# A change to a kernel

A Trainium2 kernel in Tile. Each change is traced through the code before it is run; then its result is given, and at the end why.

## The inputs

From the reference program:

~~~python
D_MODEL = 1024
BATCH = 1
SEQ = 256
DEPTH = 2
N_MIXERS = 2
PLE_DIM = 256
FFN_HIDDEN = ((8 * D_MODEL // 3 + 255) // 256) * 256
DA_HEADS = 8
DA_HEAD_DIM = D_MODEL // (2 * DA_HEADS)
Q_BLOCK = 128
NA_HEADS = 16
NA_HEAD_DIM = D_MODEL // NA_HEADS
GRID_W = 64
NA_KR = 8
NA_KC = 16
NORM_EPS = 1e-6
SUBLN_EPS = 1e-5
N_HEADS = 16
HEAD_DIM = D_MODEL // N_HEADS
HD = N_HEADS * HEAD_DIM
D_FF = ((8 * D_MODEL + 3 * 256 - 1) // (3 * 256)) * 256
BLOCK_Q = 128
N_A = DEPTH // 2
N_B = DEPTH - N_A
EPS = 1e-6
_drawn_inputs = setup_inputs
def setup_inputs(seed=0):
    out = dict(first_inputs(seed))
    for name, value in second_inputs(seed + 1).items():
        if name != "x":
            out[name + "_2"] = value
    return out
def setup_inputs(seed=0):
    import zlib
    import numpy as np
    out = dict(_drawn_inputs(seed))
    spreads = {}
    factors = {'norm_ple': 5.791,
     'da_lambda_k1': 8.0,
     'da_lambda_q2': 8.0,
     'na_b_qkv': 3.836,
     'attn_norm_g_2': 2.789,
     'shared_norm_g_2': 3.397,
     'shared_b_f_2': 5.372,
     'shared_k_norm_g_2': 8.0,
     'fox_q_norm_g_2': 8.0,
     'ple_norm_g_2': 8.0}
    for name, (base, spread) in spreads.items():
        noise = np.random.default_rng([zlib.crc32(name.encode()), seed]).standard_normal(out[name].shape)
        drawn = base * np.exp(spread * noise) if base else spread * noise
        out[name] = __import__('jax').numpy.asarray(drawn.astype(out[name].dtype))
    for name, factor in factors.items():
        out[name] = (out[name] * factor).astype(out[name].dtype)
    return out
~~~

## The kernel

This version passes the check below. Parts that the changes do not touch are left out, as marked.

~~~python
# ... lines 1 to 6 stand in the diff
from concourse.masks import make_identity
from concourse._compat import with_exitstack
F32 = mybir.dt.float32
F32R = mybir.dt.float32r
AF = mybir.ActivationFunctionType
ALU = mybir.AluOpType
AX = mybir.AxisListType
P = 128
S = 256
D = 1024
# ... lines 17 to 22 stand in the diff
BIG = 3.4e38
NEG = -1e30
LAM_INIT = 0.8 - 0.6 * math.exp(-0.3 * 0)
G_MIX, G_FFN, G_PLE, G_FIN = (0, 8), (16, 24), (32, 40), 48
G_ATT2, G_SH, G_FFN2, G_PLE2 = (56, 64), 72, (80, 88), (96, 104)
# ... lines 28 to 47 stand in the diff
            nc.scalar.activation(hi, src, AF.Identity, bias=bias),
            nc.vector.scalar_tensor_tensor(out=lo, in0=src, scalar=bias, in1=hi.bitcast(F32),
                                           op0=ALU.add, op1=ALU.subtract),
        )
    if scale is not None:
        return (
            nc.scalar.activation(hi, src, AF.Copy, scale=scale),
            nc.vector.scalar_tensor_tensor(out=lo, in0=src, scalar=scale, in1=hi.bitcast(F32),
                                           op0=ALU.mult, op1=ALU.subtract),
        )
    return (
        nc.scalar.activation(hi, src, AF.Copy),
        nc.vector.tensor_tensor(out=lo, in0=src, in1=hi.bitcast(F32), op=ALU.subtract),
    )
class Weights:
# ... lines 63 to 121 stand in the diff
    specs, C = [], {}
    def gain(i, k0):
        if i is None:
            return None
        def g(k):
            t = C["g_l2"] if i == G_L2 else gc[:, i : i + 8]
            return t[:, k0 + k : k0 + k + 1]
        return g
    def add(ap, cols, k0=0, k1=None, g=None):
        k1 = ap.shape[0] if k1 is None else k1
        for k in range(k0, k1, 4 * P):
            e = min(k1, k + 4 * P)
            specs.append(((e - k) // P, cols[1] - cols[0], [ap[k:e, cols[0] : cols[1]]],
                          gain(g, k // P)))
# ... lines 136 to 139 left out
    g512 = lambda i: (i * CG, i * CG + CG)
# ... lines 141 to 151 left out
        for cg in range(2):
            add(down, g512(cg))
        for cg in range(2):
# ... lines 155 to 162 left out
            wo = a["sb_w_o_2"][0] if i == 0 else a["fox_w_o_2"][0]
            gu = a["ffn_w_gu_2"][i]
            add_tail(wo, a["ple_w_proj_2"][i], (gu, 0), (gu, F), a["ffn_w_d_2"][i],
                     a["ple_w_gate_2"][i], G_FFN2[i], G_PLE2[i])
    def add256(ap, c, g):
        specs.append((8, 256, [ap[:, c : c + 256]], gain(g, 0)))
    for l in range(4):
# ... lines 170 to 191 stand in the diff
    h = []
    for t in range(2):
        ht = cst.tile([P, D], F32, tag=f"h{t}", name=f"h{t}")
        nc.scalar.dma_start(out=ht, in_=a["x"][0, t * P : (t + 1) * P, :])
        h.append(ht)
    gc = cst.tile([P, NG], F32, tag="gc", name="gc")
    nc.sync.dma_start(out=gc, in_=a["gains"])
    lrow = bp.tile([P, 4, 64], F32, tag="bias", name="lrow")
    nc.scalar.dma_start(out=lrow.rearrange("p a b -> p (a b)"),
                        in_=a["lam"].to_broadcast([P, 256]))
    W = Weights(nc, raw, whp, wlp, specs)
# ... lines 203 to 205 left out
    def nm(s):
        cnt[0] += 1
        return f"{s}_{cnt[0]}"
# ... lines 209 to 211 left out
    def utile(tag, shape, dt=F32):
        return up.tile(shape, dt, tag=tag, name=nm(tag), bufs=U_BUFS[tag])
    def pair(tag, shape):
        return utile(tag, shape, F32R), utile(tag, shape, F32R)
    def bank(tag):
        return psp.tile([P, 512], F32, tag=tag, name=nm("ps_" + tag), bufs=PS_BUFS[tag])
# ... lines 218 to 222 left out
    stile = lambda shape, dt=F32: st.tile(shape, dt, tag="st", name=nm("st"))
    small = lambda tag, n=1: sm.tile([P, 8], F32, tag=tag, name=nm(tag))[:, 0:n]
    split_out = functools.partial(split, nc)
    last_pow, last_mm = [None], [None]
    def power(v, n=1):
        return nc.gpsimd.tensor_tensor(out=v, in0=v, in1=mhalf[:, 0:n], op=ALU.pow)
    def norm_x(between=None):
        res = []
        bk = banks(["sc", "sc", "tr", "o"])
        for t in range(2):
            hi, lo = pair("x", [P, DC, P])
            for c4 in range(0, DC, 4):
# ... lines 235 to 238 left out
                for c in range(c4, c4 + 4, XP):
                    last = split_out(
# ... lines 241 to 245 left out
        return res
    def rstd_of(t):
        r = rp.tile([P, 2], F32, tag="rs", name=nm("rs"))
        for cg in range(2):
            nc.scalar.activation(junk, h[t][:, cg * CG : (cg + 1) * CG], AF.Square,
                                 accum_out=r[:, cg : cg + 1])
        r0 = r[:, 0:1]
        nc.gpsimd.tensor_tensor(out=r0, in0=r0, in1=r[:, 1:2], op=ALU.add)
        nc.gpsimd.tensor_scalar(r0, r0, 1.0 / D, EPS, op0=ALU.mult, op1=ALU.add)
# ... lines 255 to 267 stand in the diff
        return tuple(y[:, k0 : k0 + n, t * P : (t + 1) * P] for y in x)
    mm3_banks, mm4_banks = banks(["mm"]), banks(["mm", "mm", "mm", "kt"])
    def project(x, n=CG, bk=mm3_banks, by_t=False):
        w = W.take(2)
        res = [next(bk)[:, 0:n] for _ in range(2)]
        order = [(k, t) for k in range(2) for t in range(2)]
# ... lines 274 to 305 stand in the diff
    def constants():
        def const(tag, n, fill):
            c = cst.tile([P, n], F32, tag=tag, name=tag)
            nc.gpsimd.memset(c, fill)
            return c
        def select(ap, n, base, cm, step, fill):
            nc.gpsimd.affine_select(
                out=ap, in_=ap, pattern=[[step, n]], compare_op=ALU.is_ge, fill=fill, base=base,
# ... lines 314 to 330 left out
        ones = const("ones", P, 1.0)
# ... lines 332 to 342 left out
        sub8 = cst.tile([P, 1], F32, tag="sub8", name="sub8")
# ... lines 344 to 352 left out
        gqk8 = cst.tile([P, 1], F32, tag="gqk8", name="gqk8")
# ... lines 354 to 356 left out
        bfrow = cst.tile([P, NH], F32, tag="bfrow", name="bfrow")
# ... lines 358 to 367 left out
        C.update(ndist=ndist, wmask=wmask, smask=smask, cmask=cmask, ones=ones, tri_le=tri_le, nlam=nlam, sub8=sub8, bq8=bq8, gqk8=gqk8, bfrow=bfrow, rep=rep, g_l2=g_l2)
# ... lines 369 to 371 left out
        b = bp.tile([P, 2, 6, 64], F32, tag="bias", name=nm("nb"))
        for r2 in range(2):
# ... lines 374 to 386 left out
    def evac_each(scale, bias=None):
        def f(r, b, c0):
            for c in range(2):
# ... lines 390 to 392 left out
                else:
                    i = bias[1] + c0 + c
                    nc.scalar.activation(r[:, c], src, AF.Identity, scale=scale,
                                         bias=bias[0][:, i : i + 1])
        return f
    etile = lambda: ep.tile([P, 2, S], F32, tag="e", name=nm("e"))
    attile = lambda: atp.tile([P, 2, S], F32, tag="at", name=nm("at"))
    def scores(q, k):
        bs = [bank("sc"), bank("sc")]
        for t in range(2):
            for j in range(2):
                r0 = 64 * j
# ... lines 405 to 408 left out
    def exp_rows(b, bias, e, mn, ss, scale=-1.0):
        nc.vector.tensor_tensor_reduce(out=e, in0=b, in1=bias, scale=scale, scalar=BIG,
                                       op0=ALU.add, op1=ALU.min, accum_out=mn)
        nc.scalar.activation(e, e, AF.Exp, bias=mn, scale=-1.0, accum_out=ss)
    def diff_chunk(hd, q, k, v, oT):
        slope = 2.0 ** (-(hd + 1))
        bs = scores(q, k)
        es = [etile(), etile()]
        mn, ss, rr, cf = small("mn", 4), small("ss", 4), small("rr", 4), small("cf", 2)
        for t in range(2):
            for m in range(2):
# ... lines 420 to 425 stand in the diff
        nc.vector.scalar_tensor_tensor(out=cf, in0=s2[:, :, 0], scalar=C["nlam"], in1=r2[:, :, 1],
                                       op0=ALU.mult, op1=ALU.mult)
        for t in range(2):
            e = es[t]
            nc.vector.scalar_tensor_tensor(out=e[:, 0], in0=e[:, 1], scalar=cf[:, t : t + 1],
                                           in1=e[:, 0], op0=ALU.mult, op1=ALU.add)
        yield
        bt = bank("tr")
        btv = bt.rearrange("p (k q) -> p k q", k=2)
        for t in range(2):
            for c in range(2):
                nc.tensor.transpose(btv[:, c, t * P : (t + 1) * P],
# ... lines 438 to 462 stand in the diff
        bs = scores(q, k)
        mn, ss, rr = small("mn", 4), small("ss", 4), small("rr", 4)
        es = [etile(), etile()]
        for j in range(2):
            for t in range(2):
                i = 2 * j + t
# ... lines 469 to 474 stand in the diff
                i = 2 * j + t
                nc.vector.tensor_scalar(es[j][:, t], es[j][:, t], rr[:, i : i + 1], None,
                                        op0=ALU.mult)
        yield
        bo = bank("o")
        for j in range(2):
            bt = bank("tr")
            btv = bt.rearrange("p (k q) -> p k q", k=2)
            for t in range(2):
                for c in range(2):
                    nc.tensor.transpose(btv[:, c, t * P : (t + 1) * P],
# ... lines 486 to 498 stand in the diff
            b = bank("sc")
            nc.tensor.matmul(b[:, 0:P], qj[:, 0:P], kj[:, 0:P], start=True, stop=True)
            nc.tensor.matmul(b[:, P:384], qj[:, P:S], kj, start=True, stop=True)
            dg = b.rearrange("p (x c) -> p x c", c=S)[:, :, 0:P]
            nc.vector.tensor_tensor(out=dg, in0=dg,
# ... lines 504 to 511 stand in the diff
                nc.vector.tensor_tensor_scan(out=rev, data0=rev,
# ... lines 513 to 519 stand in the diff
            hd = 2 * hp + j
            r0 = 64 * j
            bt = bank("tr")
            for x in range(3):
# ... lines 524 to 540 stand in the diff
                                 s.rearrange("p h d -> p (h d)"), AF.Square)
            r = small("r", nh)
# ... lines 543 to 572 stand in the diff
        for j in range(2):
            b = bank("sc")
            nc.tensor.matmul(b[:, 0:P], q[0:66, j, 0:P], k[0:66, j, 0:P], start=True, stop=True)
            nc.tensor.matmul(b[:, S : 2 * S], q[0:66, j, P:S], k[0:66, j], start=True, stop=True)
            i = 2 * j
            exp_rows(b[:, 0:P], C["cmask"][:, P:S], es[j][:, 0, 0:P], mn[:, i : i + 1],
# ... lines 579 to 584 stand in the diff
            nc.vector.tensor_scalar(e[:, 0, 0:P], e[:, 0, 0:P], rr[:, 2 * j : 2 * j + 1], None,
                                    op0=ALU.mult)
            nc.vector.tensor_scalar(e[:, 1], e[:, 1], rr[:, 2 * j + 1 : 2 * j + 2], None,
                                    op0=ALU.mult)
        yield
        bo = bank("o")
        for j in range(2):
            hd = 2 * hp + j
            e = es[j]
            bt = bank("tr")
            nc.tensor.transpose(bt[:, 0:P], e[:, 0, 0:P], ident)
            nc.tensor.transpose(bt[:, P:S], e[:, 1, 0:P], ident)
# ... lines 597 to 622 stand in the diff
            ps = bank("mm")[:, 0:NH]
            nc.tensor.matmul(ps, C["tri_le"], ls[t], start=True, stop=t == 0)
            if t == 1:
                nc.tensor.matmul(ps, C["ones"], ls[0], start=False, stop=True)
            f = cst.tile([P, NH], F32, tag=f"fc{t}", name=f"fc{t}")
            nc.vector.tensor_copy(f, ps)
            fc.append(f)
        return fc
    def load_p(p_ap):
        pr = pxp.tile([P, 2, S], F32, tag="pr", name=nm("pr"))
        px = pxp.tile([P, 2, 2, S], F32R, tag="px", name=nm("px"))
        keep = tc.keep_in_program_order
        keep(nc.gpsimd.dma_start(out=pr, in_=p_ap.rearrange("(k p) s -> p k s", p=P)))
        keep(nc.scalar.activation(px[:, 0], pr, AF.Copy))
        keep(nc.vector.tensor_tensor(out=px[:, 1], in0=pr, in1=px[:, 0].bitcast(F32),
                                     op=ALU.subtract))
        return px[:, 0], px[:, 1]
    def ple_proj(x):
        w = W.take(1)[0]
        pj = [utile("pj", [P, D]) for _ in range(2)]
# ... lines 643 to 649 stand in the diff
    def add_h(t, cg, src):
        d = h[t][:, cg * CG : (cg + 1) * CG]
        nc.vector.tensor_tensor(out=d, in0=src, in1=d, op=ALU.add)
    def ffn(x, rs, extra):
        aTs = []
        bk = banks(["tr", "sc", "o", "sc"])
        for grp in range(6):
            aT = pair("a" if grp < 4 else "o", [P, 4, S])
# ... lines 658 to 666 left out
            for t in range(2):
# ... lines 668 to 675 left out
                dst = tuple(y[:, 0 : n // P, t * P : (t + 1) * P] for y in aT)
# ... lines 677 to 679 left out
        for cg in range(2):
            ps = [next(mm4_banks), next(mm4_banks)]
# ... lines 682 to 685 left out
            ws = W.take(3)
# ... lines 687 to 691 left out
    def ple(pj, last):
        x = norm_x()
        rs = [rstd_of(t) for t in range(2)]
        for cg in range(2):
            for t, ps in enumerate(project(x, bk=mm4_banks, by_t=True)):
                s = stile([P, CG])
                nc.scalar.activation(s, ps, AF.Sigmoid, scale=rs[t])
                nc.vector.tensor_tensor(out=s, in0=s, in1=pj[t][:, cg * CG : (cg + 1) * CG],
                                        op=ALU.mult)
                add_h(t, cg, s)
# ... lines 702 to 707 stand in the diff
            gf = []
            for cg in range(2):
                gt = bp.tile([P, CG], F32, tag="bias", name=nm("gf"))
                nc.gpsimd.dma_start(out=gt, in_=a["norm_final"][:, cg * CG : (cg + 1) * CG]
                                    .to_broadcast([P, CG]))
                gf.append(gt)
            rs = []
            for t in range(2):
# ... lines 716 to 720 left out
                r2 = rstd_of(t)
                nc.gpsimd.tensor_tensor(out=r2, in0=r2, in1=r1, op=ALU.mult)
                rs.append(r2)
        elif l == 3:
            x = norm_x()
            rs = [rstd_of(t) for t in range(2)]
        elif l == 0:
            order = ExitStack()
            def after(ins):
                for i in ins:
                    order.enter_context(tc.issue_after(i.ins))
            def between(t, last):
                after(last)
                if t == 0:
                    W.fetch()
                    after(W.last)
            with order:
                x = norm_x(between)
                rs = [rstd_of(t) for t in range(2)]
# ... lines 740 to 748 stand in the diff
                ek, chunk = evac_copy(1.0), diff_chunk
            elif l == 1:
                eq = evac_each(scale=0.125, bias=(C["bq8"], 0))
                ek = evac_each(scale=1.0, bias=(gc, G_BNA + 8))
                chunk = na_chunk
# ... lines 754 to 826 stand in the diff
        def extra(grp):
            if l == 0 and grp < 4:
                with tc.issue_after(last_pow[0].ins):
                    na_bias_prepare(2 * grp)
                    na_bias_prepare(2 * grp + 1)
        ffn(x, rs, extra)
# ... lines 833 to 869 left out
~~~

## The check

Each version is built for the chip and then run in the instruction-level simulator with its race detector on. The run must end, and the outputs must be finite and agree with the reference within bounds. A version can fail by a data race, a semaphore race, a deadlock, NaN or inf, wrong values, a read of memory that it has not written, or a refusal by the build. The simulator fills memory that was never written with NaN and refuses most reads of bytes that still belong to an earlier tile. Tile gives a tile its slot at its first write; tiles of one tag take their slots in the order in which the code first writes them, while other ready work may be reordered; a deadlock over slots is found when the kernel is built. The race detector takes semaphore waits and drains, with what follows from them, as order. Queue order serves between TensorE's matmuls and transposes, except in the row-tile case below; on another engine it does not order a compute instruction's write after an earlier compute instruction's read, whatever the distance. It also counts as data races, when nothing orders them, two engines on one PSUM bank and 32-partition quadrant, reads included; two matmuls from different row tiles of one tiling mode into one bank and quadrant; and two Pool instructions in which different Q7 cores both read or both write the same 16 partitions, the cores being counted from each operand's start partition. A wait on an engine's compute instruction covers its earlier compute instructions. Most reads of SBUF or PSUM bytes last written under another tensor's name are refused, padding included.

## Change 1, to the kernel above

~~~diff
--- before.py
+++ after.py
@@ -1,6 +1,6 @@
 import functools
 import math
-from contextlib import ExitStack
+from contextlib import ExitStack, contextmanager
 import concourse.bass as bass
 import concourse.tile as tile
 from concourse import mybir
@@ -17,6 +17,8 @@
 F = 2816
 DC = D // P
 CG = 512
+LEAD = 8
+IN_ORDER = [mybir.EngineType.PE, mybir.EngineType.Activation, mybir.EngineType.DVE]
 NH = 16
 EPS = 1e-6
 SUBLN_EPS = 1e-5
@@ -28,20 +30,24 @@
 G_SUB, G_BNA = 112, 113
 NG = G_BNA + 24
 G_L2 = -1
-class Pipeline:
-    def __init__(self, n):
-        self.n, self.open = n, []
-    def _finish(self):
-        for _ in self.open.pop(0):
-            pass
-    def add(self, gen):
-        next(gen)
-        self.open.append(gen)
-        if len(self.open) == self.n:
-            self._finish()
-    def end(self):
-        while self.open:
-            self._finish()
+class Flow:
+    def __init__(self, W):
+        self.at, self.todo, self.W = 0, [], W
+    def put(self, place, fn):
+        self.todo.append((place, len(self.todo), fn))
+    def later(self, groups, fn):
+        self.put(self.at + groups, fn)
+    def due(self, end=math.inf):
+        while self.todo and min(self.todo)[0] <= end:
+            first = min(self.todo)
+            self.todo.remove(first)
+            first[2]()
+    def run(self, gen):
+        for slots in gen:
+            self.at += 1
+            self.W.used += slots
+            self.W.fill(LEAD)
+            self.due(self.at)
 def split(nc, hi, lo, src, scale=None, bias=None):
     if bias is not None:
         return (
@@ -63,59 +69,68 @@
     def __init__(self, nc, raw, wh, wl, specs):
         self.nc, self.raw, self.wh, self.wl = nc, raw, wh, wl
         self.specs = specs
-        self.ready, self.i, self.n = [], 0, 0
+        self.ready, self.taken = [], 0
+        self.made = self.used = 0
+        self.pieces = self._pieces()
+    def _pieces(self):
+        nc = self.nc
+        for i, (nk, ncol, parts, gain) in enumerate(self.specs):
+            size, w = nk * ncol, min(ncol, CG)
+            t = self.raw.tile([P, 2048], F32, tag="raw", name=f"raw{i}")
+            tv = t[:, 0:size].rearrange("p (k n) -> p k n", k=nk)
+            c0 = 0
+            for ap in parts:
+                n = ap.shape[1]
+                step = nk if i else nk // 4
+                for k in range(0, nk, step):
+                    nc.sync.dma_start(
+                        out=tv[:, k : k + step, c0 : c0 + n],
+                        in_=ap[k * P : (k + step) * P, :].rearrange("(k p) n -> p k n", p=P),
+                    )
+                c0 += n
+            got, first = [], self.made
+            for a in range(0, size, w):
+                c = a % CG if w == 256 else 0
+                if c == 0:
+                    hi = self.wh.tile([P, CG], F32R, tag="wh", name=f"wh{i}_{a}")
+                    lo = self.wl.tile([P, CG], F32R, tag="wl", name=f"wl{i}_{a}")
+                got.append((hi[:, c : c + w], lo[:, c : c + w]))
+                self.last = split(nc, *got[-1], t[:, a : a + w], scale=gain and gain(a // ncol))
+                if c + w > 256:
+                    self.made += 1
+                    if a + w < size:
+                        yield
+            self.ready.append((got, first))
+            yield
+    def fill(self, n):
+        while self.made < self.used + n and next(self.pieces, self) is not self:
+            pass
     def fetch(self):
-        nc = self.nc
-        nk, ncol, parts, gain = self.specs[self.n]
-        i = self.n
-        self.n += 1
-        size = nk * ncol
-        t = self.raw.tile([P, 2048], F32, tag="raw", name=f"raw{i}")
-        hi = self.wh.tile([P, 2048], F32R, tag="wh", name=f"wh{i}")
-        lo = self.wl.tile([P, 2048], F32R, tag="wl", name=f"wl{i}")
-        tv = t[:, 0:size].rearrange("p (k n) -> p k n", k=nk)
-        c0 = 0
-        for ap in parts:
-            w = ap.shape[1]
-            step = nk if i else nk // 4
-            for k in range(0, nk, step):
-                nc.sync.dma_start(
-                    out=tv[:, k : k + step, c0 : c0 + w],
-                    in_=ap[k * P : (k + step) * P, :].rearrange("(k p) n -> p k n", p=P),
-                )
-            c0 += w
-        step = ncol if gain else 512
-        for a in range(0, size, step):
-            b = min(size, a + step)
-            w, h, l = t[:, a:b], hi[:, a:b], lo[:, a:b]
-            g = gain(a // ncol) if gain else None
-            self.last = split(nc, h, l, w, scale=g)
-        self.ready.append(
-            tuple(x[:, 0:size].rearrange("p (k n) -> p k n", k=nk) for x in (hi, lo))
-        )
-    def prefetch(self, n):
-        while self.n < len(self.specs) and self.n < self.i + n:
-            self.fetch()
+        n = len(self.ready)
+        while len(self.ready) == n:
+            next(self.pieces)
     def take(self, n=1):
-        self.prefetch(n)
-        got = self.ready[self.i : self.i + n]
-        self.ready[self.i : self.i + n] = [None] * n
-        self.i += n
-        return got
+        while len(self.ready) < self.taken + n:
+            next(self.pieces)
+        got = self.ready[self.taken : self.taken + n]
+        self.ready[self.taken : self.taken + n] = [None] * n
+        self.taken += n
+        self.used = max(self.used, got[0][1])
+        return [y[0] for y in got]
 @with_exitstack
 def two_blocks_kernel(ctx: ExitStack, tc: tile.TileContext, a: dict, out: bass.AP):
     nc = tc.nc
     PS = bass.MemoryType.PSUM
     pool = lambda name, bufs, **kw: ctx.enter_context(tc.tile_pool(name=name, bufs=bufs, **kw))
     cst = pool("cst", 1)
-    raw, whp, wlp = pool("raw", 3), pool("wh", 3), pool("wl", 3)
+    raw, whp, wlp = pool("raw", 2), pool("wh", 12), pool("wl", 12)
     up = pool("u", 4)
     pxp = pool("px", 1)
     st = pool("st", 5)
-    ep = pool("e", 4)
-    atp = pool("at", 2)
-    bp = pool("bias", 2)
-    sm = pool("sm", 3)
+    ep = pool("e", 6)
+    atp = pool("at", 4)
+    bp = pool("bias", 4)
+    sm = pool("sm", 6)
     rp = pool("rp", 4)
     drp = pool("drp", 1, space=bass.MemoryType.DRAM)
     psp = pool("psp", 1, space=PS)
@@ -170,22 +185,23 @@
         if l < 3:
             w = (a["da_w_qkv"], a["na_w_qkv"], a["sb_w_qkv_2"])[l][0]
             gm = (G_MIX[0], G_MIX[1], G_L2)[l]
-            for g in (0, 2, 4, 5):
+            for g in (0, 2, 4):
                 add(w, g512(g), g=gm)
             for c in (512, 768):
                 add256(w, c, gm)
                 add256(w, D + c, gm)
+            add(w, g512(5), g=gm)
         else:
             w, wq = a["shared_w_kvf_2"], a["fox_w_q_2"][0]
             gq = G_ATT2[1]
             add(w, g512(0), g=G_SH)
             add(w, (D + 768, 2 * D + NH), g=G_SH)
+            add(wq, g512(0), g=gq)
             add(w, g512(2), g=G_SH)
-            add(wq, g512(0), g=gq)
-            add256(w, D + 512, G_SH)
             for c in (512, 768):
                 add256(w, c, G_SH)
                 add256(wq, c, gq)
+            add256(w, D + 512, G_SH)
         tail_specs(l)
     ident = cst.tile([P, P], F32, tag="ident", name="ident")
     make_identity(nc, ident)
@@ -255,13 +271,11 @@
         last_pow[0] = power(r0)
         return r0
     def mm3(ps, x, w, first, last):
-        n = w[0].shape[1]
-        for k in range(n):
+        for k, (wh, wl) in enumerate(w):
             xh, xl = x[0][:, k], x[1][:, k]
-            nc.tensor.matmul(ps, xh, w[1][:, k], start=first and k == 0, stop=False)
-            nc.tensor.matmul(ps, xh, w[0][:, k], start=False, stop=False)
-            last_mm[0] = nc.tensor.matmul(ps, xl, w[0][:, k], start=False,
-                                          stop=last and k == n - 1)
+            nc.tensor.matmul(ps, xh, wl, start=first and k == 0, stop=False)
+            nc.tensor.matmul(ps, xh, wh, start=False, stop=False)
+            last_mm[0] = nc.tensor.matmul(ps, xl, wh, start=False, stop=last and k == len(w) - 1)
     def chunks(x, k0, n, t=None):
         if t is None:
             return tuple(y[:, k0 : k0 + n] for y in x)
@@ -274,32 +288,59 @@
         for k, t in sorted(order, key=lambda y: y[::-1]) if by_t else order:
             mm3(res[t], chunks(x[t], 4 * k, 4), w[k], k == 0, k == 1)
         return res
-    def project256(x):
-        w = W.take(1)[0]
-        res = []
-        for t in range(2):
-            ps = bank("mm")[:, 0:256]
-            mm3(ps, x[t], w, True, True)
-            res.append(ps)
-        return res
-    def project_n(x, n, by_t=False):
-        return project(x, by_t=by_t) if n == 4 else project256(x)
+    def groups(x, n, done, by_t=False, nk=2):
+        w = W.take(1 if n == 256 else 2)
+        nk = 2 if n == CG else 4
+        res = [bank("mm")[:, 0:n] for _ in range(2)]
+        order = [(k, t) for k in range(0, DC, 8 // len(w)) for t in range(2)]
+        if by_t or len(w) == 1:
+            order.sort(key=lambda y: y[::-1])
+        for k0, t in order:
+            wk = w[k0 // 4 if len(w) == 2 else 0]
+            for k in range(0, 8 // len(w), nk):
+                mm3(res[t], chunks(x[t], k0 + k, nk), wk[k : k + nk],
+                    k0 + k == 0, k0 + k + nk == DC)
+                if k0 + k + nk == DC:
+                    done(t, res[t])
+                yield 2 if n > 256 and n < CG else 1
     def keep_v(x, rs, v, c0, n=CG):
-        for t, ps in enumerate(project(x) if n == CG else project256(x)):
+        def done(t, ps):
             nc.scalar.activation(v[t][:, c0 : c0 + n], ps, AF.Copy, scale=rs[t])
-    def keep_t(x, rs, r, c0, n, evac, by_t=False):
+        return groups(x, n, done)
+    def keep_t(flow, x, rs, r, c0, n, evac, by_t=False):
         stg = []
-        for t, ps in enumerate(project_n(x, n, by_t)):
-            s = stile([P, CG])
-            nc.scalar.activation(s[:, 0 : n * P], ps, AF.Copy, scale=rs[t])
-            stg.append(s)
-        for c2 in range(0, n, 2):
+        def turn(c2):
             b = bank("kt")
             for c in range(2):
                 for t in range(2):
                     nc.tensor.transpose(b[:, (2 * c + t) * P : (2 * c + t + 1) * P],
                                         stg[t][:, (c2 + c) * P : (c2 + c + 1) * P], ident)
             evac(r[:, c2 : c2 + 2], b, c0 + c2)
+        def done(t, ps):
+            s = stile([P, CG])
+            nc.scalar.activation(s[:, 0 : n * P], ps, AF.Copy, scale=rs[t])
+            stg.append(s)
+            if t == 1:
+                for c2 in range(0, n, 2):
+                    flow.later(TURN + c2, functools.partial(turn, c2))
+        return groups(x, n * P, done, by_t)
+    @contextmanager
+    def in_order():
+        traced = nc.cur_bb.bb.instructions
+        before = traced[-1]
+        yield
+        last = {}
+        start = next(k for k in reversed(range(len(traced))) if traced[k] is before) + 1
+        for i in traced[start:]:
+            if i.engine in IN_ORDER:
+                if i.engine in last:
+                    tc.add_manual_dep(
+                        i, last[i.engine].name,
+                        mybir.DependencyInfo(mybir.DependencyClass.NoSync,
+                                             mybir.DependencyReason.DATA),
+                        reason="in_order")
+                last[i.engine] = i
+    TURN = 2
     AH = 2
     RC = 31
     junk = cst.tile([P, CG], F32, tag="junk", name="junk")
@@ -420,6 +461,7 @@
                 i = 2 * t + m
                 exp_rows(bs[m][:, t * S : (t + 1) * S], C["ndist"][t], es[t][:, m], mn[:, i : i + 1],
                          ss[:, i : i + 1], scale=-slope)
+        yield
         nc.vector.reciprocal(rr, ss)
         r2 = rr.rearrange("p (t m) -> p t m", m=2)
         s2 = ss.rearrange("p (t m) -> p t m", m=2)
@@ -438,25 +480,31 @@
                                     es[t][:, 0, c * P : (c + 1) * P], ident)
         aT = attile()
         nc.scalar.activation(aT.rearrange("p k q -> p (k q)"), bt, AF.Copy)
+        yield
         bo = bank("o")
+        on = st.tile([P, 2, P], F32, tag="on", name=nm("on"), bufs=2)
         f = small("f", 2)
         for t in range(2):
             o = bo[:, t * P : (t + 1) * P]
             for c in range(2):
                 nc.tensor.matmul(o, aT[:, c, t * P : (t + 1) * P], v[c][:, hd * P : (hd + 1) * P],
                                  start=c == 0, stop=c == 1)
-            nc.scalar.activation(junk[:, 0:P], o, AF.Square, scale=rr[:, 2 * t : 2 * t + 1],
-                                 accum_out=f[:, t : t + 1])
-        r0 = r2[:, :, 0]
+        for t in range(2):
+            nc.scalar.activation(on[:, t], bo[:, t * P : (t + 1) * P], AF.Copy,
+                                 scale=rr[:, 2 * t : 2 * t + 1])
+            nc.vector.tensor_tensor_reduce(out=junk[:, 0:P], in0=on[:, t], in1=on[:, t], scale=1.0,
+                                           scalar=0.0, op0=ALU.mult, op1=ALU.add,
+                                           accum_out=f[:, t : t + 1])
         nc.gpsimd.tensor_scalar(f, f, 1.0 / P, SUBLN_EPS, op0=ALU.mult, op1=ALU.add)
         power(f, 2)
-        nc.gpsimd.tensor_tensor(out=f, in0=f, in1=r0, op=ALU.mult)
-        on = st.tile([P, 2, P], F32, tag="on", name=nm("on"), bufs=2)
-        nc.vector.tensor_tensor(out=on, in0=bo[:, 0:S].rearrange("p (t d) -> p t d", t=2),
-                                in1=f.unsqueeze(2).to_broadcast([P, 2, P]), op=ALU.mult)
+        yield
+        nc.vector.tensor_tensor(out=on, in0=on, in1=f.unsqueeze(2).to_broadcast([P, 2, P]),
+                                op=ALU.mult)
+        yield
+        bt = bank("tr")
         for t in range(2):
-            nc.tensor.transpose(bo[:, S + t * P : S + (t + 1) * P], on[:, t], ident)
-        split_out(oT[0], oT[1], bo[:, S : 2 * S], scale=C["sub8"])
+            nc.tensor.transpose(bt[:, t * P : (t + 1) * P], on[:, t], ident)
+        split_out(oT[0], oT[1], bt[:, 0:S], scale=C["sub8"])
     def na_chunk(hp, q, k, v, oT):
         bias = bp.tile([P, 2, 384], F32, tag="bias", name=nm("nb"))
         nc.gpsimd.dma_start(out=bias.rearrange("p j e -> p (j e)"), in_=nb_dram[hp])
@@ -469,6 +517,7 @@
                 o0 = (2 - 2 * t) * 64
                 exp_rows(bs[j][:, t * S : (t + 1) * S], bias[:, j, o0 : o0 + S], es[j][:, t],
                          mn[:, i : i + 1], ss[:, i : i + 1])
+        yield
         nc.vector.reciprocal(rr, ss)
         for j in range(2):
             for t in range(2):
@@ -486,13 +535,14 @@
                                         es[j][:, t, c * P : (c + 1) * P], ident)
             aT = attile()
             nc.scalar.activation(aT.rearrange("p k q -> p (k q)"), bt, AF.Copy)
+            yield
             hd = 2 * hp + j
             for c in range(2):
                 nc.tensor.matmul(bo[64 * j : 64 * j + 64, 0:S], v[c][:, hd * 64 : (hd + 1) * 64],
                                  aT[:, c], start=c == 0, stop=c == 1)
         split_out(oT[0], oT[1], bo[:, 0:S], bias=gc[:, G_BNA + 16 + hp : G_BNA + 17 + hp])
     def stick_chunk(hp, q, k, v, oT):
-        ws = []
+        ws, cs, bs = [], [], []
         for j in range(2):
             r0 = 64 * j
             qj, kj = q[r0 : r0 + 64], k[r0 : r0 + 64]
@@ -504,8 +554,12 @@
                                     in1=C["smask"].unsqueeze(1).to_broadcast([P, 2, P]), op=ALU.add)
             w = etile().rearrange("p a b -> p (a b)")[:, 0:384]
             c = etile().rearrange("p a b -> p (a b)")[:, 0:384]
+            nc.scalar.activation(c, b[:, 0:384], AF.Sigmoid, scale=-1.0)
             nc.scalar.activation(w, b[:, 0:384], AF.Sigmoid)
-            nc.scalar.activation(c, b[:, 0:384], AF.Sigmoid, scale=-1.0)
+            ws.append(w)
+            cs.append(c)
+        yield
+        for w, c in zip(ws, cs):
             for x0, n in ((0, P), (P, S)):
                 rev = bass.AP(tensor=c.tensor, offset=c.offset + x0 + n - 1,
                               ap=[list(c.ap[0]), [-1, n]])
@@ -513,7 +567,6 @@
                                              data1=C["ones"][:, 0:1].to_broadcast([P, n]),
                                              initial=1.0, op0=ALU.mult, op1=ALU.min)
             nc.vector.tensor_tensor(out=w[:, 0:383], in0=w[:, 0:383], in1=c[:, 1:384], op=ALU.mult)
-            ws.append(w)
         yield
         bo = bank("o")
         for j in range(2):
@@ -524,17 +577,44 @@
                 nc.tensor.transpose(bt[:, x * P : (x + 1) * P], ws[j][:, x * P : (x + 1) * P], ident)
             av = attile().rearrange("p k q -> p (k q)")[:, 0:384]
             nc.scalar.activation(av, bt[:, 0:384], AF.Copy)
+            yield
             o = bo[r0 : r0 + 64]
             nc.tensor.matmul(o[:, 0:S], v[0][:, hd * 64 : (hd + 1) * 64], av[:, 0:S],
                              start=True, stop=False)
             nc.tensor.matmul(o[:, P:S], v[1][:, hd * 64 : (hd + 1) * 64], av[:, S:384],
                              start=False, stop=True)
         split_out(oT[0], oT[1], bo[:, 0:S])
-    def fox_keep(pss, rs, fc, c0, n, is_q):
-        res = [utile("a", [P, 4, S]) for _ in range(n // 2)]
+    def fox_keep(flow, x, rs, fc, res, c0, n, is_q, turn_after, by_t=False):
         nh, h0 = 2 * n, 2 * c0
         gas = []
-        for t, ps in enumerate(pss):
+        def turn(h2):
+            g = slice(h2, h2 + 4)
+            for t in range(2):
+                f = fc[t][:, h0 + h2 : h0 + h2 + 4].unsqueeze(2)
+                one = C["ones"][:, 0:4].unsqueeze(2)
+                if is_q:
+                    nc.gpsimd.tensor_copy(gas[t][:, g, 64:65], f)
+                    nc.gpsimd.tensor_copy(gas[t][:, g, 65:66], one)
+                else:
+                    nc.gpsimd.tensor_copy(gas[t][:, g, 64:65], one)
+                    nc.gpsimd.tensor_scalar(gas[t][:, g, 65:66], f, -1.0, None, op0=ALU.mult)
+            for h in (h2, h2 + 2):
+                b = bank("kt")
+                for j in range(2):
+                    for t in range(2):
+                        nc.tensor.transpose(b[0:66, (2 * j + t) * P : (2 * j + t + 1) * P],
+                                            gas[t][:, h + j], ident)
+                dst = res[h // 4][0:66, h % 4 : h % 4 + 2].rearrange("p h s -> p (h s)")
+                if is_q:
+                    nc.scalar.activation(dst, b[0:66], AF.Copy, scale=C["gqk8"][0:66])
+                else:
+                    nc.vector.tensor_copy(dst, b[0:66])
+        def normed(s, r):
+            ga = bp.tile([P, 8, 66], F32, tag="bias", name=nm("ga"))[:, 0:nh]
+            nc.vector.tensor_tensor(out=ga[:, :, 0:64], in0=s,
+                                    in1=r.unsqueeze(2).to_broadcast([P, nh, 64]), op=ALU.mult)
+            gas.append(ga)
+        def done(t, ps):
             s, sq = stile([P, 8, 64])[:, 0:nh], stile([P, 8, 64])[:, 0:nh]
             nc.scalar.activation(s.rearrange("p h d -> p (h d)"), ps, AF.Copy, scale=rs[t])
             nc.scalar.activation(sq.rearrange("p h d -> p (h d)"),
@@ -543,30 +623,11 @@
             nc.vector.tensor_reduce(out=r, in_=sq, axis=AX.X, op=ALU.add)
             nc.gpsimd.tensor_scalar(r, r, 1.0 / 64, EPS, op0=ALU.mult, op1=ALU.add)
             power(r, nh)
-            ga = bp.tile([P, 8, 66], F32, tag="bias", name=nm("ga"))[:, 0:nh]
-            nc.vector.tensor_tensor(out=ga[:, :, 0:64], in0=s,
-                                    in1=r.unsqueeze(2).to_broadcast([P, nh, 64]), op=ALU.mult)
-            f = fc[t][:, h0 : h0 + nh].unsqueeze(2)
-            one = C["ones"][:, 0:nh].unsqueeze(2)
-            if is_q:
-                nc.gpsimd.tensor_copy(ga[:, :, 64:65], f)
-                nc.gpsimd.tensor_copy(ga[:, :, 65:66], one)
-            else:
-                nc.gpsimd.tensor_copy(ga[:, :, 64:65], one)
-                nc.gpsimd.tensor_scalar(ga[:, :, 65:66], f, -1.0, None, op0=ALU.mult)
-            gas.append(ga)
-        for h2 in range(0, nh, 2):
-            b = bank("kt")
-            for j in range(2):
-                for t in range(2):
-                    nc.tensor.transpose(b[0:66, (2 * j + t) * P : (2 * j + t + 1) * P],
-                                        gas[t][:, h2 + j], ident)
-            dst = res[h2 // 4][0:66, h2 % 4 : h2 % 4 + 2].rearrange("p h s -> p (h s)")
-            if is_q:
-                nc.scalar.activation(dst, b[0:66], AF.Copy, scale=C["gqk8"][0:66])
-            else:
-                nc.vector.tensor_copy(dst, b[0:66])
-        return res
+            flow.later(2, lambda: normed(s, r))
+            if t == 1:
+                for h2 in range(0, nh, 4):
+                    flow.later(turn_after + h2 // 2, functools.partial(turn, h2))
+        return groups(x, n * P, done, by_t)
     def fox_chunk(hp, q, k, v, oT):
         es = [etile(), etile()]
         mn, ss, rr = small("mn", 4), small("ss", 4), small("rr", 4)
@@ -579,6 +640,7 @@
                      ss[:, i : i + 1])
             exp_rows(b[:, S : 2 * S], C["cmask"], es[j][:, 1], mn[:, i + 1 : i + 2],
                      ss[:, i + 1 : i + 2])
+        yield
         nc.vector.reciprocal(rr, ss)
         for j in range(2):
             e = es[j]
@@ -597,26 +659,24 @@
             nc.tensor.transpose(bt[:, S:384], e[:, 1, P:S], ident)
             av = attile().rearrange("p k q -> p (k q)")[:, 0:384]
             nc.scalar.activation(av, bt[:, 0:384], AF.Copy)
+            yield
             o = bo[64 * j : 64 * j + 64]
             nc.tensor.matmul(o[:, 0:S], v[0][:, hd * 64 : (hd + 1) * 64], av[:, 0:S],
                              start=True, stop=False)
             nc.tensor.matmul(o[:, P:S], v[1][:, hd * 64 : (hd + 1) * 64], av[:, S:384],
                              start=False, stop=True)
         split_out(oT[0], oT[1], bo[:, 0:S])
-    def log_sigmoid(pss, rs):
-        ls = []
-        for t, ps in enumerate(pss):
-            f = cst.tile([P, NH], F32, tag=f"f{t}", name=f"f{t}")
-            nc.vector.scalar_tensor_tensor(out=f, in0=ps, scalar=rs[t], in1=C["bfrow"], op0=ALU.mult,
-                                           op1=ALU.add)
-            l = cst.tile([P, NH], F32, tag=f"l{t}", name=f"l{t}")
-            nc.scalar.activation(l, f, AF.Abs)
-            nc.scalar.activation(l, l, AF.Exp, scale=-1.0)
-            nc.scalar.activation(l, l, AF.Ln, bias=1.0)
-            nc.vector.scalar_tensor_tensor(out=l, in0=f, scalar=0.0, in1=l, op0=ALU.min,
-                                           op1=ALU.subtract)
-            ls.append(l)
-        return ls
+    def log_sigmoid(t, ps, rs):
+        f = cst.tile([P, NH], F32, tag=f"f{t}", name=f"f{t}")
+        nc.vector.scalar_tensor_tensor(out=f, in0=ps, scalar=rs[t], in1=C["bfrow"], op0=ALU.mult,
+                                       op1=ALU.add)
+        l = cst.tile([P, NH], F32, tag=f"l{t}", name=f"l{t}")
+        nc.scalar.activation(l, f, AF.Abs)
+        nc.scalar.activation(l, l, AF.Exp, scale=-1.0)
+        nc.scalar.activation(l, l, AF.Ln, bias=1.0)
+        nc.vector.scalar_tensor_tensor(out=l, in0=f, scalar=0.0, in1=l, op0=ALU.min,
+                                       op1=ALU.subtract)
+        return l
     def cumsum(ls):
         fc = []
         for t in range(2):
@@ -643,7 +703,7 @@
         for t in range(2):
             for cg in range(2):
                 ps = next(mm4_banks)
-                mm3(ps, chunks(x, 0, 2, t), tuple(y[:, :, cg * CG : (cg + 1) * CG] for y in w),
+                mm3(ps, chunks(x, 0, 2, t), w[cg::2],
                     True, True)
                 nc.scalar.activation(pj[t][:, cg * CG : (cg + 1) * CG], ps, AF.Copy)
         return pj
@@ -702,6 +762,12 @@
                 if last:
                     nc.sync.dma_start(out=out[0, t * P : (t + 1) * P, cg * CG : (cg + 1) * CG],
                                       in_=h[t][:, cg * CG : (cg + 1) * CG])
+    PLACES = [
+        [(s, s + 2, s + 4, s + 6, s + 8, s + 9) for s in (20, 24.2, 28.4, 32.6, 36.8, 41, 45.2, 49.4)],
+        [(s, s + 2, s + 4, s + 6, s + 8) for s in (20, 24.2, 28.4, 32.6, 36.8, 41, 45.2, 49.4)],
+        [(s, s + 2, s + 4, s + 6, s + 8) for s in (20, 24.2, 28.4, 32.6, 36.8, 41, 45.2, 49.4)],
+        [(s, s + 2, s + 4, s + 6, s + 8) for s in (26, 29.6, 33.2, 36.8, 41.5, 45, 49.5, 52)],
+    ]
     for l in range(4):
         if l == 2:
             x = norm_x()
@@ -740,9 +806,28 @@
         else:
             x = norm_x()
             rs = [rstd_of(t) for t in range(2)]
-        o2 = lambda: pair("o", [P, 4, S])
-        cut = lambda y, c: tuple(z[:, c] for z in y)
+        oTs = [pair("o", [P, 4, S]) for _ in range(2)]
+        cut = lambda c: tuple(z[:, c % 4] for z in oTs[c // 4])
         p_ap = a["pT"][l] if l < 2 else a["pT_2"][l - 2]
+        flow = Flow(W)
+        v = [utile("a", [P, D]) for _ in range(2)]
+        b4 = []
+        def wo_first():
+            b4.extend(next(mm4_banks) for _ in range(4))
+            for cg in range(2):
+                w = W.take(1)[0]
+                for t in range(2):
+                    for k in (0, 2):
+                        mm3(b4[2 * cg + t], chunks(oTs[0], k, 2, t),
+                            w[k : k + 2], k == 0, False)
+                        yield 1
+            ws.extend(W.take(2))
+            for cg in range(2):
+                for t in range(2):
+                    mm3(b4[2 * cg + t], chunks(oTs[1], 0, 2, t),
+                        ws[cg][0:2], False, False)
+                    yield 0
+        ws = []
         if l < 3:
             if l == 0:
                 eq = evac_each(scale=lambda c: 0.125 * 2.0 ** (c + 1))
@@ -754,73 +839,57 @@
             else:
                 eq, ek, chunk = evac_copy(0.125), evac_copy(1.0), stick_chunk
             q, k = utile("a", [P, 4, S]), utile("a", [P, 4, S])
-            keep_t(x, rs, q, 0, 4, eq, True)
-            keep_t(x, rs, k, 0, 4, ek)
-            if l == 0:
-                with tc.issue_after(last_pow[0].ins):
-                    constants()
-            v = [utile("a", [P, D]) for _ in range(2)]
-            W.prefetch(AH)
-            oTs = [o2(), o2()]
-            run = Pipeline(2)
-            for c in range(4):
-                run.add(chunk(c, q[:, c], k[:, c], v, cut(oTs[0], c)))
-                if c == 0:
-                    keep_v(x, rs, v, 0)
-            keep_v(x, rs, v, CG)
-            px = load_p(p_ap)
+            qk = [utile("a", [P, 4, S]) for _ in range(2)]
+            qs = [q[:, c] for c in range(4)] + [y[:, c] for y in qk for c in range(2)]
+            ks = [k[:, c] for c in range(4)] + [y[:, 2 + c] for y in qk for c in range(2)]
+            work = [keep_t(flow, x, rs, q, 0, 4, eq, True), keep_t(flow, x, rs, k, 0, 4, ek),
+                    keep_v(x, rs, v, 0)]
             for c0 in (4, 6):
-                qk = utile("a", [P, 4, S])
-                keep_t(x, rs, qk[:, 0:2], c0, 2, eq)
-                keep_t(x, rs, qk[:, 2:4], c0, 2, ek)
-                W.prefetch(AH)
-                for c in range(2):
-                    run.add(chunk(c0 + c, qk[:, c], qk[:, 2 + c], v, cut(oTs[1], c0 - 4 + c)))
-            run.end()
+                y = qk[c0 // 2 - 2]
+                work += [keep_t(flow, x, rs, y[:, 0:2], c0, 2, eq),
+                         keep_t(flow, x, rs, y[:, 2:4], c0, 2, ek)]
+            work += [keep_v(x, rs, v, CG), wo_first()]
+            places = PLACES[l]
         else:
+            chunk = fox_chunk
             tc.keep_in_program_order(
                 nc.scalar.preload_act_table_set("natural_log_exp_and_others"))
-            kp = project(x, by_t=True)
-            v = [utile("a", [P, D]) for _ in range(2)]
-            fp = project(x, 256 + NH)
+            ls, fc = [], []
+            def values_gates(t, ps):
+                nc.scalar.activation(v[t][:, 768:1024], ps[:, 0:256], AF.Copy, scale=rs[t])
+                ls.append(log_sigmoid(t, ps[:, 256 : 256 + NH], rs))
+                if t == 1:
+                    flow.later(5, lambda: fc.extend(cumsum(ls)))
+            q, k = ([utile("a", [P, 4, S]) for _ in range(2)] for _ in range(2))
+            qs, ks = ([y[c // 2][:, 2 * (c % 2) : 2 * (c % 2) + 2] for c in range(4)] for y in (q, k))
+            keep = lambda *y: fox_keep(flow, x, rs, fc, *y)
+            work = [keep(k, 0, 4, False, 10, True), groups(x, 256 + NH, values_gates),
+                    keep(q, 0, 4, True, 4), keep_v(x, rs, v, 0)]
+            for c0 in (4, 6):
+                y = [[utile("a", [P, 4, S])] for _ in range(2)]
+                for z, u in zip((ks, qs), y):
+                    z += [u[0][:, 0:2], u[0][:, 2:4]]
+                work += [keep(y[0], c0, 2, False, 4), keep(y[1], c0, 2, True, 4)]
+            work += [keep_v(x, rs, v, CG, 256), wo_first()]
+            places = PLACES[l]
+        for c in range(8):
+            gen = chunk(c, qs[c], ks[c], v, cut(c))
+            for n in places[c]:
+                flow.put(n, functools.partial(next, gen, None))
+        px = []
+        flow.put(24, lambda: px.extend(load_p(p_ap)))
+        with in_order():
+            for i, y in enumerate(work):
+                flow.run(y)
+                if l == 0 and i == 1:
+                    with tc.issue_after(last_pow[0].ins):
+                        constants()
+            flow.due()
             for t in range(2):
-                nc.scalar.activation(v[t][:, 768:1024], fp[t][:, 0:256], AF.Copy, scale=rs[t])
-            ls = log_sigmoid([y[:, 256 : 256 + NH] for y in fp], rs)
-            keep_v(x, rs, v, 0)
-            with tc.issue_after(last_mm[0].ins):
-                fc = cumsum(ls)
-            k = fox_keep(kp, rs, fc, 0, 4, False)
-            q = fox_keep(project(x), rs, fc, 0, 4, True)
-            keep_v(x, rs, v, CG, 256)
-            px = load_p(p_ap)
-            oTs = [o2(), o2()]
-            run = Pipeline(2)
-            W.prefetch(AH)
-            two = lambda y, c: y[c // 2][:, 2 * (c % 2) : 2 * (c % 2) + 2]
-            for c in range(4):
-                run.add(fox_chunk(c, two(q, c), two(k, c), v, cut(oTs[0], c)))
-            for c0 in (4, 6):
-                k = fox_keep(project256(x), rs, fc, c0, 2, False)
-                q = fox_keep(project256(x), rs, fc, c0, 2, True)
-                W.prefetch(AH)
-                for c in range(2):
-                    run.add(fox_chunk(c0 + c, two(q, c), two(k, c), v, cut(oTs[1], c0 - 4 + c)))
-            run.end()
-        b4 = [next(mm4_banks) for _ in range(4)]
-        acc = [[b4[0], b4[2]], [b4[1], b4[3]]]
-        for cg in range(2):
-            w = W.take(1)[0]
-            for t in range(2):
-                mm3(acc[t][cg], chunks(oTs[0], 0, 4, t), w, True, False)
-        ws = W.take(2)
-        part = lambda w, c: tuple(y[:, c : c + 2] for y in w)
-        for cg in range(2):
-            for t in range(2):
-                mm3(acc[t][cg], chunks(oTs[1], 0, 2, t), part(ws[cg], 0), False, False)
-        for t in range(2):
-            for cg in range(2):
-                mm3(acc[t][cg], chunks(oTs[1], 2, 2, t), part(ws[cg], 2), False, True)
-                add_h(t, cg, acc[t][cg])
+                for cg in range(2):
+                    ps = b4[2 * cg + t]
+                    mm3(ps, chunks(oTs[1], 2, 2, t), ws[cg][2:4], False, True)
+                    add_h(t, cg, ps)
         x = norm_x()
         rs = [rstd_of(t) for t in range(2)]
         pj = ple_proj(px)
~~~

### Trace

1. The hunks in order.
- Imports and constants: `LEAD = 8`, `IN_ORDER`.
- `Pipeline` gives way to `Flow`, which keeps a counter `at` and a list of timed callbacks.
- `Weights` now splits into [P, 512] pieces. Pools become raw 3→2, wh/wl 3→12 smaller, e 6, at 4, bias 4, sm 6.
- Spec order: for l<3, `g512(5)` moves after the 256-wide specs. Layer 3 is reordered too.
- `mm3` takes a list of (hi, lo) pieces.
- `groups`, `keep_v`, `keep_t` and `in_order` are new or become generators. PSUM tags are mm and kt, staging is st.
- The four chunk functions get more yields. `diff_chunk` moves its last transposes to bank tr.
- `fox_keep` and `log_sigmoid` are reshaped to work per t. `ple_proj` slices `w[cg::2]`.
- `PLACES` gives the schedule of chunk segments. The layer body builds `work`, and `wo_first` starts the output projection.

2. Weight slots. A (4,512) spec makes 4 pieces, an (8,256) spec makes 8 half pieces in 4 tiles, and a (4,272) spec makes 4. Is `used` in step? 512 wide: 8 groups × 1 = 8 slots. 256 wide: 4 × 1 = 4. 272 wide: 4 × 2 = 8. All match `made`. The worst case is `by_t`: after group 4 `used` is 4 and `made` is 12, and all of slots 0 to 11 are live, which exactly fits 12 buffers. Group 5 is traced before the next `fill`, so it releases slots 0 and 1 first. This closes.

3. `w[cg::2]` in `ple_proj`: two k chunks of 1024 columns split as k0c0, k0c1, k1c0, k1c1. The slice therefore gives k0 and k1 of one cg, as before.

4. Can `min(self.todo)` tie on place and length and so compare functions? The closest pair is in layer 3 at place 19. The k turn has (19, 43), and the normed of q, put at `at` = 17, has (19, 42). At 35 the pairs are (35, 37) and (35, 35). At 39 they are 32 and 29, at 43 they are 26 and 24. For l = 0, place 41 has (41, 30) from chunk 5 and (41, 24) from the last turn. No tie appears.

5. Segments per chunk. `diff_chunk` has 5 yields, hence 6 segments, and its row of `PLACES` has 6 entries. `na_chunk`, `stick_chunk` and `fox_chunk` have 4 yields and 5 entries. Each generator runs to its end.

6. Tile pressure under program order. Stick chunks take four e tiles. At s+4.2 the previous chunk still holds one `w`, so 5 of 6 are live. `bo` lives from s+6 to s+8, and the next chunk's from s+10.2, so one o bank at a time. For `cumsum`, at 16, two q banks and one more of mm are live. `PS_BUFS` is left out, so its numbers cannot be checked. SBUF growth: e +4 KiB, at +4 KiB, bias +6 KiB, raw −8 KiB, and wh/wl unchanged at 24 KiB each. The total cannot be formed.

7. The counter for l<3. `work` is q (8 groups, `at` 0→8), k (→16), `keep_v(x, rs, v, 0)` (→24), four 256-wide `keep_t`, `keep_v(x, rs, v, CG)`, `wo_first()`. For n=256, `W.take(1)` gives `len(w)` = 1 and `nk` = 4. The order is (0,0), (0,1) with k = 0 and 4, which is 4 groups each. Four of them bring `at` from 24 to 40. The second value projection runs from 40 to 48.

8. When are columns 512:1024 of `v` written? n = 512, so `nk` = 2 and the order is (0,t0), (0,t1), (4,t0), (4,t1), two groups each. `done(0, …)` comes in the sixth group, with `at` = 45, and `done(1, …)` in the eighth, with `at` = 47. `done` holds the only write: `nc.scalar.activation(v[t][:, c0 : c0 + n], …)`.

9. When does chunk 4 read them? In layer 0 its places are 36.8, 38.8, 40.8, 42.8, 44.8, 45.8. Segment 1 is scores and exp, 2 is reciprocal and combine, 3 is transposes and `aT`. Segment 4 holds `nc.tensor.matmul(o, aT[…], v[c][:, hd * P : (hd + 1) * P], …)`. With hd = 4 that is columns 512:640. `due(43)` runs the callback at 42.8 once `at` becomes 43.

10. Could something else have filled those bytes? `keep_v(…, 0)` covers 0:512 only, and `v` is a fresh pair of `utile("a", [P, D])` in this layer. The matmul is traced before the activation, so Tile sees a read followed by a write and orders the write after the read. `in_order` fixes PE and Activation in the traced order besides, so no schedule can repair it. For comparison, chunk 0 reads columns 0:128 at place 26, after `at` = 24, when the first half is complete. Chunk 3 reads 384:512 at 38.6, also fine.

11. Layer 3 against the same question. Chunk 4 starts at 41.5, so its value matmul comes at 47.5. `keep_v(x, rs, v, CG, 256)` finishes both t by `at` = 47, and `due(48)` runs after. That one is in time. Layers 1 and 2 share the starts of layer 0: segment 4 of chunk 4 is at 42.8 and reads columns 512:576, again too early.

12. The remaining places. `wo_first` reads `oTs[0]` from `at` = 48. Chunk 3 ends at 41.6, in time. `oTs[1]` 0:2 is read from 56 on, and chunk 5 ends at 50. The last two columns follow `flow.due()`. `constants()` is traced at 16, before chunk 0 at 20. `q` and `k` for chunk 4 are turned at 29 and 33, before 36.8.

13. Weighing. The certain fault is in layer 0: chunk 4 multiplies by `v` columns 512:640 before any instruction has written them. They are bytes of a tile that is otherwise half written, in the first layer, where the memory holds the NaN fill or an earlier tile's bytes. It precedes any value comparison. Reporting as NaN is the nearest alternative, but the direct cause is a read of unwritten memory. The forecast is a failure by that read.

Verdict before the run: it reads memory that it has not written, or goes out of bounds (chance of passing: 4 in 100).

### Result

The version read memory that it had not written, or went out of bounds.

~~~text
RuntimeError: Attempt to read data for sbuf tensor a_15_182 (id: 32) accessed memory that's uninitialized
~~~

## Trying a fix

Steps 8 to 11 found it: `a_15_182` matches a tile of tag `a`, here `v`, read at place 42.8 before the copies made at 45 and 47. Chunk 4's value segment needs a place above 47 in layers 0 to 2; shifting whole chunks preserves their spacing.

~~~diff
--- before.py
+++ after.py
@@ -764,7 +764,7 @@
                                       in_=h[t][:, cg * CG : (cg + 1) * CG])
     PLACES = [
-        [(s, s + 2, s + 4, s + 6, s + 8, s + 9) for s in (20, 24.2, 28.4, 32.6, 36.8, 41, 45.2, 49.4)],
-        [(s, s + 2, s + 4, s + 6, s + 8) for s in (20, 24.2, 28.4, 32.6, 36.8, 41, 45.2, 49.4)],
-        [(s, s + 2, s + 4, s + 6, s + 8) for s in (20, 24.2, 28.4, 32.6, 36.8, 41, 45.2, 49.4)],
+        [(s, s + 2, s + 4, s + 6, s + 8, s + 9) for s in (20, 24.2, 28.4, 32.6, 41.2, 45.4, 49.6, 53.8)],
+        [(s, s + 2, s + 4, s + 6, s + 8) for s in (20, 24.2, 28.4, 32.6, 41.2, 45.4, 49.6, 53.8)],
+        [(s, s + 2, s + 4, s + 6, s + 8) for s in (20, 24.2, 28.4, 32.6, 41.2, 45.4, 49.6, 53.8)],
         [(s, s + 2, s + 4, s + 6, s + 8) for s in (26, 29.6, 33.2, 36.8, 41.5, 45, 49.5, 52)],
     ]
~~~

Chunk 4 now reads `v` at 47.2, which `due(48)` runs after both copies. Chunk 5 ends by 54.4, before `wo_first` reads its column from 56; chunks 6 and 7 finish by `flow.due()`. The new places are fractional, so they tie with no integer callback, and the 4.2 spacing leaves the slot counts alone. Left-out buffer counts and faults that the stop in layer 0 hid remain the risk, but a pass is likelier. Chance of passing: 80 in 100.

The patched version passed the check.

The pass confirms the later places in layers 0 to 2, though layers 1 and 2 were not tested alone; the patched version was not run on a chip. It cures the fault: chunk 4's value matmul is now traced after both copies. It gives up chunk 4's overlap with the last 256-wide projection (`at` 36 to 40), where its first two segments stood; its first three segments now stand beside the second value projection. Of chunk 7, the last two segments in layer 0 and the last one in layers 1 and 2 now run in `flow.due()` with no groups between. Moving that projection and its weight spec earlier is another place to mend.

## Why change 1 failed

The deciding rule is the check's: a matmul's read of SBUF bytes that nothing has written is refused. Tile orders accesses as they are traced, so the later activation can only be placed behind the matmul. Before the change `keep_v(x, rs, v, CG)` stood ahead of the loop `for c0 in (4, 6)` that added chunks 4 to 7, so both halves of `v` were written first. By the code, a chip would multiply by stale bytes and give wrong attention output (not run).

The trace in hindsight. Steps 7 to 10 decided it and hold when recounted. Step 11 holds too: layers 1 and 2 read too early at 42.8, while layer 3 is in time, and the patched version leaves layer 3's row as it was. The trace missed a second early read in layers 0 to 2: chunk 5's segment 4 stood at 41 + 6 = 47, and `due(47)` runs before the eighth group makes the copy into `v[1]`. The patch moves it to 51.4 and so mends it too. The result settles that the read is reported before any NaN in an output. Step 6 left the bank count open because `PS_BUFS` is not printed; that the version was built and ran to the read settles that no slot deadlock or lack of space stopped the build.

To carry over. When a kernel's work is rescheduled by hand-set place numbers, compute for each deferred segment the counter at which every column slice it reads is written, above all for a producer moved to the end of the work list. Tile orders accesses as traced and does not move a late write ahead of an early read.
